# A change to a kernel

A Trainium2 kernel in Tile for eight cores. Each change is traced through the code before it is run; then its result is given, and at the end why.

## The inputs

From the reference program:

~~~python
D_MODEL = 1024
BATCH = 1
SEQ = 512
DEPTH = 1
N_HEADS = 8
HEAD_DIM = 64
ATTN_WIDTH = N_HEADS * HEAD_DIM
Q_BLOCK = 128
CONV_WIDTH = D_MODEL // 2
CONV_KERNEL = 31
N_EXPERTS = 32
TOP_K = 4
D_EXPERT = D_MODEL
SWIGLU_LIMIT = 7.0
SWIGLU_ALPHA = 1.702
MOE_BLOCK = 128
RMS_EPS = 1e-5
LN_EPS = 1e-5
N_MOD = 6
COL_SIZES = (CONV_WIDTH, CONV_WIDTH,
             ATTN_WIDTH, ATTN_WIDTH, ATTN_WIDTH,
             N_HEADS,
             D_MODEL, D_MODEL)
IN_COLS = sum(COL_SIZES)
kernel_name = "hybrid_conv_fox_moe_block"
_drawn_inputs = setup_float32
def setup_float32(seed: int = 0) -> dict:
    key = jax.random.key(0)
    ks = jax.random.split(key, 24)
    f32 = jnp.float32
    L, D = DEPTH, D_MODEL
    def nrm(k, shape, fan_in, mult=1.0):
        return jax.random.normal(k, shape, f32) * (mult * fan_in ** -0.5)
    return {
        "x": jax.random.normal(ks[0], (BATCH, SEQ, D), f32),
        "c": jax.random.normal(ks[1], (BATCH, D), f32),
        "w_ada": nrm(ks[2], (L, D, N_MOD * D), D, 0.5),
        "b_ada": 0.02 * jax.random.normal(ks[3], (L, N_MOD * D), f32),
        "norm1_g": 1.0 + 0.05 * jax.random.normal(ks[4], (L, D), f32),
        "w_in": nrm(ks[5], (L, D, IN_COLS), D),
        "b_forget": jax.random.uniform(ks[6], (L, N_HEADS), f32, 1.0, 4.0),
        "conv_w": nrm(ks[7], (L, CONV_KERNEL, CONV_WIDTH), CONV_KERNEL),
        "conv_b": 0.02 * jax.random.normal(ks[8], (L, CONV_WIDTH), f32),
        "conv_ln_g": 1.0 + 0.05 * jax.random.normal(ks[9], (L, CONV_WIDTH), f32),
        "conv_ln_b": 0.02 * jax.random.normal(ks[10], (L, CONV_WIDTH), f32),
        "w_conv_out": nrm(ks[11], (L, CONV_WIDTH, D), CONV_WIDTH),
        "w_attn_out": nrm(ks[12], (L, ATTN_WIDTH, D), ATTN_WIDTH),
        "w_out": nrm(ks[13], (L, D, D), D),
        "norm2_g": 1.0 + 0.05 * jax.random.normal(ks[14], (L, D), f32),
        "w_router": nrm(ks[15], (L, D, N_EXPERTS), D),
        "b_router": 0.01 * jax.random.normal(ks[16], (L, N_EXPERTS), f32),
        "w_exp_in": nrm(ks[17], (L, N_EXPERTS, D, 2 * D_EXPERT), D),
        "b_exp_in": 0.02 * jax.random.normal(ks[18], (L, N_EXPERTS, 2 * D_EXPERT), f32),
        "w_exp_out": nrm(ks[19], (L, N_EXPERTS, D_EXPERT, D), D_EXPERT),
        "b_exp_out": 0.02 * jax.random.normal(ks[20], (L, N_EXPERTS, D), f32),
        "final_g": 1.0 + 0.05 * jax.random.normal(ks[21], (D,), f32),
    }
def setup_float32(seed=0):
    import zlib
    import numpy as np
    out = dict(_drawn_inputs(seed))
    spreads = {}
    factors = {'norm1_g': 4.135,
     'conv_b': 6.753,
     'conv_ln_g': 5.32,
     'conv_ln_b': 23.459,
     'b_router': 14.196,
     'b_exp_in': 8.0,
     'b_exp_out': 24.911,
     'norm2_g': 3.296}
    for name, (base, spread) in spreads.items():
        noise = np.random.default_rng([zlib.crc32(name.encode()), seed]).standard_normal(out[name].shape)
        drawn = base * np.exp(spread * noise) if base else spread * noise
        out[name] = __import__('jax').numpy.asarray(drawn.astype(out[name].dtype))
    for name, factor in factors.items():
        out[name] = (out[name] * factor).astype(out[name].dtype)
    return out
def setup_inputs():
    return {k: jnp.asarray(v).astype(jnp.bfloat16) for k, v in setup_float32(0).items()}
~~~

## The kernel

This version passes the check below.

~~~python
import ml_dtypes
import numpy as np
import concourse.bass as bass
from concourse import mybir
BF = mybir.dt.bfloat16
F32 = mybir.dt.float32
AF = mybir.ActivationFunctionType
OP = mybir.AluOpType
AX = mybir.AxisListType
GROUPS = [list(range(8))]
AXES = ("core_a", "core_b", "hbm")
P = 128
DBG = None
WARM1 = 6
SMAX = float(1.0 / (1.0 + np.exp(-1.702 * 7.0)))
def input_shard_spec():
    return {
        "w_ada": (None, None, AXES),
        "b_ada": (None, AXES),
        "b_forget": (None, AXES),
        "conv_w": (None, None, AXES),
        "conv_b": (None, AXES),
        "w_exp_in": (None, AXES, None, None),
        "b_exp_in": (None, AXES, None),
        "w_exp_out": (None, AXES, None, None),
    }
def _constants():
    i = np.arange(P)
    ident = np.eye(P)
    neg = np.where(i[None, :] > i[:, None], -1e30, 0.0)
    tri = (i[:, None] <= i[None, :]).astype(np.float32)
    ones = np.ones((P, P))
    iota = np.broadcast_to((i + 1.0)[None, :], (P, P))
    ident2 = (i[:, None] % 64 == np.arange(64)[None, :]).astype(np.float32)
    sel = (16 * np.arange(4)[None, :, None] + (i % 16)[:, None, None] == np.arange(64)[None, None, :]).reshape(P, 256)
    return np.concatenate([ident, neg, tri, ones, iota, ident2, sel], 1).astype(ml_dtypes.bfloat16)
def kernel(tc, ins, outs):
    nc = tc.nc
    dbg = DBG or (lambda *a: None)
    V, A, T, G, Y = nc.vector, nc.scalar, nc.tensor, nc.gpsimd, nc.sync
    cdram = nc.inline_tensor(_constants(), "kconst")
    pid = nc.sync.partition_id()
    gpid = nc.gpsimd.partition_id()
    from contextlib import ExitStack
    with ExitStack() as st:
        cp = st.enter_context(tc.tile_pool(name="const", bufs=1))
        ps = st.enter_context(tc.tile_pool(name="ps", bufs=8, space=bass.MemoryType.PSUM))
        sched = st.enter_context(tc.manual_schedule())
        wp = st.enter_context(tc.tile_pool(name="wexp", bufs=14))
        stage = ExitStack()
        p1 = stage.enter_context(tc.tile_pool(name="p1", bufs=1))
        def bank(dt=F32):
            return ps.tile([P, 512] if dt == F32 else [P, 1024], dt, tag="b", name="b")
        def chunk(name, dt=BF):
            return wp.tile([P, 4096] if dt == BF else [P, 2048], dt, tag="w", name=name)
        def after(dma, *insts):
            for i in insts:
                tc.add_manual_dep(dma.ins, i.ins.name, mybir.DependencyInfo(mybir.DependencyClass.Sync, mybir.DependencyReason.DATA), reason="queue pacing")
            return dma
        A.preload_act_table_set("natural_log_exp_and_others")
        mTt = cp.tile([P, 8, 6], F32, name="mT")
        rcc = p1.tile([P, 4, 64], BF, name="rcc")
        rca = p1.tile([P, 4, 64], BF, name="rca")
        rg = p1.tile([P, 8, 2, 64], BF, name="rg")
        hall = cp.tile([P, 4, 1024], BF, name="hall")
        gl = cp.tile([P, 4, 4], F32, name="gl")
        ex1 = ExitStack()
        cc = ex1.enter_context(tc.collective(replica_groups=GROUPS, shared_outs=[mTt[:], rcc[:], rca[:], rg[:], hall[:], gl[:]], sems=6))
        def send(i, dst, src, **k):
            inc = cc.remote_dma_broadcast_einops(dst, src, remote_sem=cc.sems[i], **k)
            return lambda: cc.wait_inc(cc.sems[i], inc, acquire=[dst])
        c8 = cp.tile([P, 8], BF, name="c8")
        A.dma_start(out=c8[:], in_=ins["c"][0].rearrange("(k p) -> p k", p=P))
        wada = []
        for h in range(2):
            t = chunk("wada")[:, 0:3072].rearrange("p (k f) -> p k f", k=4)
            Y.dma_start(out=t, in_=ins["w_ada"][0, 512 * h:512 * (h + 1), :].rearrange("(k p) f -> p k f", p=P))
            wada.append(t)
        kc = cp.tile([P, 960], BF, name="kc")
        A.dma_start(out=kc[:], in_=cdram[:, :])
        ident, neg, tri, ones, iota = (kc[:, 128 * j:128 * (j + 1)] for j in range(5))
        ident2 = kc[:, 640:704]
        sel64 = kc[:, 704:960].rearrange("p (q f) -> p q f", q=4)
        xt = chunk("xt").rearrange("p (t d) -> p t d", t=4)
        xr = ins["x"][0].rearrange("(t p) d -> p t d", p=P)
        for t in range(4):
            Y.dma_start(out=xt[:, t], in_=xr[:, t])
        ones32 = cp.tile([P, P], F32, name="ones32")
        G.memset(ones32[:], 1.0)
        bada = cp.tile([P, 6], BF, name="bada")
        G.dma_start(out=bada[:], in_=ins["b_ada"][0].rearrange("(k p) -> p k", p=P))
        vecs = cp.tile([16, P], BF, name="vecs")
        G.dma_start(out=vecs[0:8], in_=ins["norm1_g"][:, :].rearrange("o (k p) -> (o k) p", p=P))
        G.dma_start(out=vecs[8:16], in_=ins["norm2_g"][:, :].rearrange("o (k p) -> (o k) p", p=P))
        cb = p1.tile([64, 1], BF, name="cb")
        G.dma_start(out=cb[:], in_=ins["conv_b"][:, :].rearrange("o p -> p o"))
        bfg = p1.tile([P, 1], BF, name="bfg")
        G.dma_start(out=bfg[:], in_=ins["b_forget"][:, :].to_broadcast([P, 1]))
        lnv = p1.tile([8, P], BF, name="lnv")
        G.dma_start(out=lnv[0:4].rearrange("q (r p) -> q r p", p=16), in_=ins["conv_ln_g"][0].rearrange("(r q p) -> q r p", q=4, p=16))
        G.dma_start(out=lnv[4:8].rearrange("q (r p) -> q r p", p=16), in_=ins["conv_ln_b"][0].rearrange("(r q p) -> q r p", q=4, p=16))
        cwv = p1.tile([16, P], BF, name="cwv")
        G.memset(cwv[:], 0.0)
        cwr = ins["conv_w"][0]
        G.dma_start(out=cwv[0:16, 0:64], in_=cwr[0:31:2, :])
        G.dma_start(out=cwv[0:15, 64:128], in_=cwr[1:31:2, :])
        ck = chunk("wz")
        cs_ = chunk("ws")
        cg = chunk("wg")
        kf = lambda t, o, n: t[:, o:o + 8 * n].rearrange("p (k f) -> p k f", k=8)
        wzq, wzu, wzv, wzg0 = kf(ck, 0, P), kf(ck, 1024, P), kf(ck, 2048, 65), kf(ck, 2568, P)
        wsq, wsl, wsu, wzg1 = kf(cs_, 0, P), kf(cs_, 1024, P), kf(cs_, 2048, P), kf(cs_, 3072, P)
        wsv, wsg0, wsg1 = kf(cg, 0, 65), kf(cg, 520, P), kf(cg, 1544, P)
        win = ins["w_in"][0].rearrange("(k p) f -> p k f", p=P)
        win_dmas = []
        for t, dst, src, n in ((wzq, 0, 1024, 64), (wzq, 64, 1536, 64), (wzv, 64, 2560, 1), (wzv, 0, 2048, 64), (wzu, 64, 512, 64), (wzu, 0, 0, 64),
                               (wzg0, 0, 2568, 128), (wzg1, 0, 3592, 128)):
            win_dmas.append(Y.dma_start(out=t[:, :, dst:dst + n], in_=win[:, :, bass.ds(pid * n + src, n)]))
        def branch_weights(name):
            t = chunk(name).rearrange("p (q d) -> p q d", q=4)
            d = []
            for q in range(4):
                d.append(Y.dma_start(out=t[:, q], in_=ins[name][0].rearrange("(r q p) d -> q r p d", q=4, p=16)[q]))
            return t, d
        wcv, wcv_d = branch_weights("w_conv_out")
        wat, wat_d = branch_weights("w_attn_out")
        wo, wo_d = [], []
        for h in range(2):
            t = chunk("wo").rearrange("p (k d) -> p k d", k=4)
            wo_d.append(Y.dma_start(out=t, in_=ins["w_out"][0, 512 * h:512 * (h + 1)].rearrange("(k p) d -> p k d", p=P)))
            wo.append(t)
        w1t, w2t, exp_d = [], [], []
        for e in range(4):
            w1 = ins["w_exp_in"][0, e].rearrange("(k p) f -> p k f", p=P)
            w2 = ins["w_exp_out"][0, e].rearrange("(k p) f -> p k f", p=P)
            pieces = {}
            for h in range(2):
                for g in range(2):
                    t = chunk("w1").rearrange("p (k f) -> p k f", k=8)
                    c0 = g * 1024 + h * 512
                    exp_d.append((Y, t, w1[:, :, c0:c0 + 512]))
                    pieces[h, g] = t
            w1t.append(pieces)
            l2 = []
            for h in range(2):
                t = chunk("w2").rearrange("p (k f) -> p k f", k=4)
                exp_d.append((Y, t, w2[:, 4 * h:4 * h + 4, :]))
                l2.append(t)
            w2t.append(l2)
        exp_i = iter(exp_d)
        def load(n, *gate):
            for _ in range(n):
                _y, t, src = next(exp_i)
                d = Y.dma_start(out=t, in_=src)
                if gate:
                    after(d, *gate)
        ec = cp.tile([P, 8], F32, name="ec")
        A.activation(ec[:], c8[:], AF.Exp, scale=-1.0)
        V.tensor_scalar(ec[:], ec[:], 1.0, None, OP.add)
        V.reciprocal(ec[:], ec[:])
        V.tensor_tensor(ec[:], ec[:], c8[:], OP.mult)
        sT = cp.tile([P, 8, 2], BF, name="sT")
        V.tensor_copy(sT[:, :, 0], ec[:])
        V.tensor_tensor(sT[:, :, 1], ec[:], sT[:, :, 0], OP.subtract)
        i32 = cp.tile([P, P], F32, name="i32")
        V.tensor_copy(i32[:], ident)
        pm = bank()
        for h in range(2):
            for j in range(6):
                c = 12 * h + 2 * j
                for k in range(4):
                    T.matmul(pm[:, c:c + 2], wada[h][:, k, 128 * j:128 * (j + 1)], sT[:, 4 * h + k], start=(k == 0), stop=(k == 3))
        m6 = cp.tile([P, 6], F32, name="m6")
        V.tensor_reduce(m6[:], pm[:, 0:24].rearrange("p (h j t) -> p j h t", h=2, t=2), AX.XY, OP.add)
        im6 = V.tensor_add(m6[:], m6[:], bada[:])
        after(win_dmas[0], im6)
        send(0, mTt[:], m6[:], repeat="R p f -> S p R f")()
        mT = mTt[:].rearrange("p r f -> p (r f)")
        sh1, sc1, g1, sh2, sc2, g2 = (mT[:, 8 * j:8 * j + 8] for j in range(6))
        def warm(n):
            b = bank()
            for _ in range(n):
                T.matmul(b[:], ident, kc[:, 0:512], start=True, stop=True)
        xT = chunk("xT").rearrange("p (k f) -> p k f", k=8)
        ss = p1.tile([P, 4], F32, name="ss")
        junkA = p1.tile([P, 1024], BF, name="junkA", tag="t1")
        junkV = p1.tile([P, 1024], BF, name="junkV", tag="t2")
        for t in range(4):
            b = bank(BF)
            for k in range(8):
                T.transpose(b[:, 128 * k:128 * (k + 1)], xt[:, t, 128 * k:128 * (k + 1)], ident)
            (A.copy if t in (1, 3) else V.tensor_copy)(xT[:, :, 128 * t:128 * (t + 1)], b[:].rearrange("p (k f) -> p k f", k=8))
            if t in (0, 2):
                A.activation(junkA[:], xt[:, t], AF.Square, accum_out=ss[:, t:t + 1])
            elif t == 1:
                V.scalar_tensor_tensor(junkV[:], xt[:, t], 1.0, xt[:, t], OP.mult, OP.mult, accum_out=ss[:, t:t + 1])
        A.activation(junkA[:], xt[:, 3], AF.Square, accum_out=ss[:, 3:4])
        b = bank(BF)
        T.transpose(b[:, 0:16], vecs[:], ident[0:16, 0:16])
        T.transpose(b[:, 24:40], cwv[:], ident[0:16, 0:16])
        vT = cp.tile([P, 40], F32, name="vT")
        V.tensor_copy(vT[:, 0:16], b[:, 0:16])
        V.tensor_copy(vT[:, 24:40], b[:, 24:40])
        lnT, cwT = vT[:, 16:24], vT[:, 24:40]
        warm(WARM1)
        a1 = cp.tile([P, 8], F32, name="a1")
        V.scalar_tensor_tensor(a1[:], sc1, 1.0, vT[:, 0:8], OP.add, OP.mult)
        a2 = cp.tile([P, 8], F32, name="a2")
        shb = cp.tile([P, 8], BF, name="shb")
        shw = p1.tile([P, 8, P], BF, name="shw", tag="t3")
        A.copy(shb[:], sh1)
        A.copy(shw[:], sh1.unsqueeze(2).to_broadcast([P, 8, P]))
        for k in range(8):
            V.tensor_scalar(wsq[:, k], wzq[:, k], a1[:, k:k + 1], None, OP.mult)
        V.tensor_scalar(ss[:], ss[:], 1.0 / 1024, 1e-5, OP.mult, OP.add)
        A.activation(ss[:], ss[:], AF.Ln)
        rs1 = p1.tile([P, 4], F32, name="rs1")
        A.activation(rs1[:], ss[:], AF.Exp, scale=-0.5)
        for k in range(8):
            V.tensor_scalar(wsv[:, k], wzv[:, k], a1[:, k:k + 1], None, OP.mult)
        dgr = p1.tile([P, 4, P], F32, name="dgr", tag="dgr", bufs=2)
        for t in range(4):
            V.tensor_scalar(dgr[:, t], i32[:], rs1[:, t:t + 1], None, OP.mult)
        for k in range(8):
            V.scalar_tensor_tensor(wsl[:, k], wzq[:, k], a1[:, k:k + 1], wsq[:, k], OP.mult, OP.subtract)
        for k in range(8):
            A.activation(wsu[:, k], wzu[:, k], AF.Copy, scale=a1[:, k:k + 1])
        tri32 = cp.tile([P, P], F32, name="tri32")
        G.tensor_copy(tri32[:], tri)
        vh = p1.tile([P, 4, P], BF, name="vh")
        G.memset(vh[:], 1.0)
        vl = p1.tile([P, 4, P], BF, name="vl")
        G.memset(vl[:], 0.0)
        apad = p1.tile([P, 544], BF, name="apad")
        G.memset(apad[:], 0.0)
        cbf = p1.tile([64, 1], F32, name="cbf")
        G.tensor_copy(cbf[:], cb[:])
        G.tensor_scalar(a2[:], sc2, 1.0, None, OP.add)
        G.tensor_tensor(a2[:], a2[:], vT[:, 8:16], OP.mult)
        wd = p1.tile([P, 16, 64], BF, name="wd")
        zb = cp.tile([P, 4], F32, name="zb")
        nzb = cp.tile([P, 4], F32, name="nzb")
        def zmm(b, w, start, stop):
            for k in range(8):
                T.matmul(b[:], w[:, k], xT[:, k], start=(start and k == 0), stop=(stop and k == 7))
        def zbias(wr_):
            b = bank()
            for k in range(8):
                T.matmul(b[:, 0:1], wr_[:, k], shb[:, k:k + 1], start=(k == 0), stop=(k == 7))
            return b
        bq = bank()
        zmm(bq, wsq, True, False)
        b0 = zbias(wzq)
        pvb = bank()
        for k in range(8):
            T.matmul(pvb[:, 0:65], shw[:, k], wzv[:, k], start=(k == 0), stop=(k == 7))
        pv = bank()
        for t in range(4):
            for k in range(8):
                T.matmul(pv[:, 65 * t:65 * t + 65], xT[:, k, 128 * t:128 * (t + 1)], wsv[:, k], start=(k == 0), stop=(k == 7))
        prs = bank()
        T.matmul(prs[:], ones32[:], dgr[:].rearrange("p t f -> p (t f)"), start=True, stop=True)
        zmm(bq, wsl, False, True)
        rsb = p1.tile([P, 512], F32, name="rsb")
        vb = p1.tile([P, 65], F32, name="vb")
        V.tensor_copy(zb[:, 0:1], b0[:, 0:1])
        V.tensor_copy(vb[:], pvb[:, 0:65])
        V.tensor_add(vb[:, 64:65], vb[:, 64:65], bfg[:])
        vf = p1.tile([P, 4, 65], F32, name="vf")
        for t in range(4):
            V.scalar_tensor_tensor(vf[:, t], pv[:, 65 * t:65 * t + 65], rs1[:, t:t + 1], vb[:], OP.mult, OP.add)
        fa = p1.tile([P, 4], F32, name="fa")
        fl = p1.tile([P, 4], F32, name="fl")
        V.tensor_copy(fl[:].unsqueeze(2), vf[:, :, 64:65])
        A.activation(fa[:], fl[:], AF.Abs)
        A.activation(fa[:], fa[:], AF.Exp, scale=-1.0)
        A.activation(fa[:], fa[:], AF.Ln, bias=1.0)
        ls = p1.tile([P, 4], F32, name="ls")
        V.scalar_tensor_tensor(ls[:], fl[:], 0.0, fa[:], OP.min, OP.subtract)
        A.copy(rsb[:], prs[:])
        pf = bank()
        T.matmul(pf[:, 0:4], tri32[:], ls[:], start=True, stop=False)
        for t in range(1, 4):
            T.matmul(pf[:, t:4], ones32[:], ls[:, 0:4 - t], start=False, stop=(t == 3))
        b1_ = zbias(wzu)
        bu = bank()
        zmm(bu, wsu, True, True)
        for k in range(8):
            A.activation(wsg0[:, k], wzg0[:, k], AF.Copy, scale=a1[:, k:k + 1])
        tq = p1.tile([P, 512], F32, name="zt", tag="zt", bufs=3)
        HI = p1.tile([P, 512], BF, name="HI")
        LO = p1.tile([P, 512], BF, name="LO")
        kh = p1.tile([64, 512], BF, name="kh")
        kl = p1.tile([64, 512], BF, name="kl")
        nf = p1.tile([P, 4], F32, name="nf")
        nf3 = p1.tile([P, 4, 3], BF, name="nf3")
        rem = p1.tile([P, 4], F32, name="rem")
        V.tensor_tensor(tq[:], bq[:], rsb[:], OP.mult)
        A.activation(HI[:], tq[:], AF.Identity, bias=zb[:, 0:1])
        V.tensor_scalar(nf[:], pf[:, 0:4], -8.0, None, OP.mult)
        V.tensor_copy(nf3[:, :, 0], nf[:])
        V.tensor_sub(rem[:], nf[:], nf3[:, :, 0])
        V.tensor_copy(nf3[:, :, 1], rem[:])
        V.tensor_sub(nf3[:, :, 2], rem[:], nf3[:, :, 1])
        G.tensor_copy(vh[:, :, 0:64], vf[:, :, 0:64])
        G.tensor_tensor(vl[:, :, 0:64], vf[:, :, 0:64], vh[:, :, 0:64], OP.subtract)
        G.tensor_tensor(wd[:], ident2.unsqueeze(1).to_broadcast([P, 16, 64]), cwT.unsqueeze(2).to_broadcast([P, 16, 64]), OP.mult)
        bf_ = bank(BF)
        for t in range(4):
            T.transpose(bf_[0:3, 128 * t:128 * (t + 1)], nf3[:, t, :], ident)
        fr = p1.tile([3, 512], BF, name="fr")
        V.scalar_tensor_tensor(LO[:], tq[:], zb[:, 0:1], HI[:], OP.add, OP.subtract)
        A.copy(fr[:], bf_[0:3, 0:512])
        V.tensor_copy(kh[:], HI[64:128])
        V.tensor_copy(kl[:], LO[64:128])
        V.tensor_copy(zb[:, 1:2], b1_[:, 0:1])
        V.tensor_scalar(nzb[:, 1:2], b1_[:, 0:1], -1.0, None, OP.mult)
        tu = p1.tile([P, 512], F32, name="zt", tag="zt", bufs=3)
        V.tensor_tensor(tu[:], bu[:], rsb[:], OP.mult)
        for k in range(8):
            G.tensor_scalar(wsg1[:, k], wzg1[:, k], a1[:, k:k + 1], None, OP.mult)
        sg = p1.tile([P, 512], F32, name="sg", tag="t4")
        A.activation(sg[64:128], tu[64:128], AF.Exp, scale=-1.0, bias=nzb[64:128, 1:2])
        A.activation(sg[64:128], sg[64:128], AF.Ln, bias=1.0)
        A.activation(sg[0:64], sg[64:128], AF.Exp, scale=-1.0)
        brb = p1.tile([64, 32], BF, name="brb")
        G.dma_start(out=brb[:], in_=ins["b_router"][:, :].to_broadcast([64, 32]))
        wr = p1.tile([P, 8, 32], BF, name="wr")
        G.dma_start(out=wr[:], in_=ins["w_router"][0].rearrange("(k p) f -> p k f", p=P))
        b2 = p1.tile([32, 1024], BF, name="b2")
        G.dma_start(out=b2[:], in_=ins["b_exp_out"][0])
        fgb = cp.tile([64, 1024], BF, name="fgb")
        G.dma_start(out=fgb[:], in_=ins["final_g"][:].unsqueeze(0).to_broadcast([64, 1024]))
        b1 = cp.tile([P, 2048], BF, name="b1")
        for e in range(4):
            G.dma_start(out=b1[32 * e:32 * e + 1], in_=ins["b_exp_in"][0, e:e + 1, :])
        sh2r = p1.tile([64, 1024], F32, name="sh2r", tag="t6")
        def rows(src, dst, m):
            out = []
            for h in range(2):
                dg = p1.tile([P, 4, P], F32, name="dg", tag="dgr", bufs=2)
                for k in range(4):
                    G.tensor_scalar(dg[:, k], i32[:], src[:, 4 * h + k:4 * h + k + 1], None, OP.mult)
                out.append((dg, dst, m, h))
            return out
        def rows_mm(r):
            for dg, dst, m, h in r:
                b = bank()
                T.matmul(b[0:m, :], ones32[:, 0:m], dg[:].rearrange("p k f -> p (k f)"), start=True, stop=True)
                A.copy(dst[0:m, 512 * h:512 * (h + 1)], b[0:m, :])
        rsh = rows(sh2, sh2r, 64)
        sbs, pes = [], []
        for i in range(4):
            n = 128 * (i + 1)
            q0 = slice(128 * i, n)
            sb = bank()
            T.matmul(sb[:, 0:n], HI[0:64, q0], kh[:, 0:n], start=True, stop=False)
            T.matmul(sb[:, 0:n], LO[0:64, q0], kh[:, 0:n], start=False, stop=False)
            T.matmul(sb[:, 0:n], HI[0:64, q0], kl[:, 0:n], start=False, stop=False)
            T.matmul(sb[:, 128 * i:n], ident, neg, start=False, stop=False)
            T.matmul(sb[:, 0:n], ones[0:3, :], fr[:, 0:n], start=False, stop=True)
            sbs.append(sb)
        nm = p1.tile([P, 4], F32, name="nm")
        for i in range(4):
            n = 128 * (i + 1)
            V.tensor_reduce(nm[:, i:i + 1], sbs[i][:, 0:n], AX.X, OP.max)
            V.tensor_scalar(nm[:, i:i + 1], nm[:, i:i + 1], -0.125, None, OP.mult)
            pe = p1.tile([P, 512], BF, name=f"pe{i}", tag=f"pe{i}")
            A.activation(pe[:, 0:n], sbs[i][:, 0:n], AF.Exp, bias=nm[:, i:i + 1], scale=0.125)
            pes.append(pe)
            if i == 1:
                V.scalar_tensor_tensor(apad[0:64, 30:542], tu[0:64], zb[0:64, 1:2], sg[0:64], OP.add, OP.mult)
                V.tensor_copy(apad[64:128, 29:541], apad[0:64, 30:542])
        b2_ = zbias(wzg0)
        V.tensor_scalar(nzb[:, 2:3], b2_[:, 0:1], -1.0, None, OP.mult)
        bg0 = bank()
        zmm(bg0, wsg0, True, True)
        pat = bank()
        ptbs = []
        for i in range(4):
            n = 128 * (i + 1)
            pt = bank(BF)
            for kb in range(i + 1):
                T.transpose(pt[:, 128 * kb:128 * (kb + 1)], pes[i][:, 128 * kb:128 * (kb + 1)], ident)
            ptb = p1.tile([P, 512], BF, name=f"ptb{i}", tag=f"ptb{i}")
            V.tensor_copy(ptb[:, 0:n], pt[:, 0:n])
            ptbs.append(ptb)
        pc = bank()
        for m in range(16):
            T.matmul(pc[0:64, :], wd[:, m], apad[:, 2 * m:2 * m + 512], start=(m == 0), stop=(m == 15))
        for i in range(4):
            q0 = slice(128 * i, 128 * (i + 1))
            for kb in range(i + 1):
                T.matmul(pat[:, q0], vh[:, kb, :], ptbs[i][:, 128 * kb:128 * (kb + 1)], start=(kb == 0), stop=False)
            for kb in range(i + 1):
                T.matmul(pat[:, q0], vl[:, kb, :], ptbs[i][:, 128 * kb:128 * (kb + 1)], start=False, stop=(kb == i))
        b3_ = zbias(wzg1)
        bg1 = bank()
        zmm(bg1, wsg1, True, True)
        sndc = p1.tile([64, 8, 64], BF, name="sndc")
        snda = p1.tile([64, 8, 64], BF, name="snda")
        isc = V.tensor_scalar(sndc[:], pc[0:64, :].rearrange("p (s f) -> p s f", s=8), cbf[:], None, OP.add)
        rcp = p1.tile([64, 512], F32, name="rcp", tag="t5")
        A.activation(rcp[:], pat[64:128, :], AF.Ln)
        A.activation(rcp[:], rcp[:], AF.Exp, scale=-1.0)
        isa = V.tensor_tensor(snda[:].rearrange("p s f -> p (s f)"), pat[0:64, :], rcp[:], OP.mult)
        dbg("sndc", sndc)
        dbg("snda", snda)
        sgt = p1.tile([P, 8, 2, 64], BF, name="sgt")
        V.tensor_scalar(nzb[:, 3:4], b3_[:, 0:1], -1.0, None, OP.mult)
        for w, bg in ((0, bg0), (1, bg1)):
            tg = p1.tile([P, 512], F32, name="zt", tag="zt", bufs=3)
            V.tensor_tensor(tg[:], bg[:], rsb[:], OP.mult)
            A.activation(tg[:], tg[:], AF.Exp, scale=-1.0, bias=nzb[:, 2 + w:3 + w])
            A.activation(tg[:], tg[:], AF.Ln, bias=1.0)
            A.activation(sgt[:, :, w, :], tg[:].rearrange("p (s f) -> p s f", s=8), AF.Exp, scale=-1.0)
        b = bank(BF)
        T.transpose(b[:, 0:8], lnv[:], ident[0:8, 0:8])
        V.tensor_copy(vT[:, 16:24], b[:, 0:8])
        load(1)
        load(3, isa)
        wc = send(1, rcc[:], sndc[:], rearrange="R (q p) S f -> S (R p) q f", sizes={"q": 4})
        wa = send(2, rca[:], snda[:], rearrange="R (q p) S f -> S (R p) q f", sizes={"q": 4})
        wc()
        wa()
        send(3, rg[:], sgt[:], rearrange="R p S g f -> S p R g f")()
        rows_mm(rsh)
        pmu = bank()
        for r in range(4):
            T.matmul(pmu[:, 0:64], ones, rcc[:, r, :], start=(r == 0), stop=(r == 3))
        mu = p1.tile([P, 64], F32, name="mu")
        V.tensor_scalar(mu[:], pmu[:, 0:64], 1.0 / 512, None, OP.mult)
        cen = p1.tile([P, 4, 64], F32, name="cen", tag="ptb0")
        V.tensor_tensor(cen[:], rcc[:], mu[:].unsqueeze(1).to_broadcast([P, 4, 64]), OP.subtract)
        sq = p1.tile([P, 4, 64], BF, name="sq")
        A.activation(sq[:], cen[:], AF.Square)
        for r in range(4):
            T.matmul(pmu[:, 64:128], ones, sq[:, r, :], start=(r == 0), stop=(r == 3))
        pao = bank()
        for d in range(8):
            for r in range(4):
                T.matmul(pao[:, 64 * d:64 * (d + 1)], wat[:, r, 128 * d:128 * (d + 1)], rca[:, r, :], start=(r == 0), stop=(r == 3))
        g2b = cp.tile([P, 1024], F32, name="g2b")
        rg2 = rows(g2, g2b, P)
        V.tensor_tensor(cen[:], cen[:], lnT[:, 0:4].unsqueeze(2).to_broadcast([P, 4, 64]), OP.mult)
        rl = p1.tile([P, 64], F32, name="rl")
        V.tensor_scalar(rl[:], pmu[:, 64:128], 1.0 / 512, 1e-5, OP.mult, OP.add)
        A.activation(rl[:], rl[:], AF.Ln)
        A.activation(rl[:], rl[:], AF.Exp, scale=-0.5)
        V.tensor_tensor(cen[:], cen[:], rl[:].unsqueeze(1).to_broadcast([P, 4, 64]), OP.mult)
        V.tensor_tensor(cen[:], cen[:], lnT[:, 4:8].unsqueeze(2).to_broadcast([P, 4, 64]), OP.add)
        el = p1.tile([P, 4, 64], F32, name="el", tag="ptb1")
        A.activation(el[:], cen[:], AF.Exp, scale=-1.0)
        A.activation(el[:], el[:], AF.Ln, bias=1.0)
        A.activation(el[:], el[:], AF.Exp, scale=-1.0)
        act = p1.tile([P, 4, 64], BF, name="act")
        V.tensor_tensor(act[:], el[:], cen[:], OP.mult)
        wr32 = p1.tile([P, 8, 32], F32, name="wr32")
        G.tensor_copy(wr32[:], wr[:])
        wra = p1.tile([P, 8, 32], F32, name="wra")
        G.tensor_tensor(wra[:], wr32[:], a2[:].unsqueeze(2).to_broadcast([P, 8, 32]), OP.mult)
        shr = p1.tile([P, 8, 64], F32, name="shr", tag="dgr", bufs=2)
        G.tensor_copy(shr[:], sh2.unsqueeze(2).to_broadcast([P, 8, 64]))
        xoT = p1.tile([P, 8, 64], F32, name="xoT")
        G.tensor_copy(xoT[:], xT[:, :, bass.ds(gpid * 64, 64)])
        ga2 = p1.tile([P, 8], F32, name="ga2")
        G.tensor_tensor(ga2[:], g1, a2[:], OP.mult)
        xa = p1.tile([P, 8, 64], F32, name="xa", tag="t5")
        G.tensor_tensor(xa[:], xoT[:], a2[:].unsqueeze(2).to_broadcast([P, 8, 64]), OP.mult)
        rows_mm(rg2)
        pco = bank()
        for d in range(8):
            for r in range(4):
                T.matmul(pco[:, 64 * d:64 * (d + 1)], wcv[:, r, 128 * d:128 * (d + 1)], act[:, r, :], start=(r == 0), stop=(r == 3))
        plb = bank()
        for k in range(8):
            T.matmul(plb[0:64, 0:32], shr[:, k, :], wr32[:, k, :], start=(k == 0), stop=(k == 7))
        m1 = p1.tile([P, 8, 64], F32, name="m1", tag="t1")
        m2 = p1.tile([P, 8, 64], F32, name="m2", tag="t2")
        mix = p1.tile([P, 8, 64], BF, name="mix", tag="pe0")
        V.tensor_tensor(m2[:], pao[:].rearrange("p (d f) -> p d f", d=8), rg[:, :, 1, :], OP.mult)
        V.tensor_tensor(m1[:], pco[:].rearrange("p (d f) -> p d f", d=8), rg[:, :, 0, :], OP.mult)
        V.tensor_add(mix[:], m1[:], m2[:])
        dbg("mix", mix)
        lb = p1.tile([64, 32], F32, name="lb")
        V.tensor_add(lb[:], plb[0:64, 0:32], brb[:])
        x2 = p1.tile([P, 8, 64], F32, name="x2", tag="t4")
        ub = p1.tile([P, 8, 64], BF, name="ub", tag="pe1")
        sq2 = p1.tile([P, 8, 64], BF, name="sq2", tag="pe2")
        for h in range(4):
            px = bank()
            for d in (2 * h, 2 * h + 1):
                for k in range(8):
                    T.matmul(px[:, 64 * d - 128 * h:64 * (d + 1) - 128 * h], wo[k // 4][:, k % 4, 128 * d:128 * (d + 1)], mix[:, k, :], start=(k == 0), stop=(k == 7))
            for d in (2 * h, 2 * h + 1):
                pd = px[:, 64 * d - 128 * h:64 * (d + 1) - 128 * h]
                V.scalar_tensor_tensor(x2[:, d], pd, g1[:, d:d + 1], xoT[:, d], OP.mult, OP.add)
                V.scalar_tensor_tensor(ub[:, d], pd, ga2[:, d:d + 1], xa[:, d], OP.mult, OP.add)
            A.activation(sq2[:, 2 * h:2 * h + 2], x2[:, 2 * h:2 * h + 2], AF.Square)
        pr = bank()
        for d in range(8):
            T.matmul(pr[0:64, 0:1], sq2[:, d, :], ones[:, 0:1], start=(d == 0), stop=(d == 7))
        put = bank(BF)
        for k in range(8):
            T.transpose(put[0:64, 128 * k:128 * (k + 1)], ub[:, k, :], ident)
        r2 = p1.tile([64, 1], F32, name="r2")
        V.tensor_scalar(r2[:], pr[0:64, 0:1], 1.0 / 1024, 1e-5, OP.mult, OP.add)
        A.activation(r2[:], r2[:], AF.Ln)
        A.activation(r2[:], r2[:], AF.Exp, scale=-0.5)
        h2s = p1.tile([64, 1024], BF, name="h2s")
        ih2 = V.scalar_tensor_tensor(h2s[:], put[0:64, :], r2[:], sh2r[:], OP.mult, OP.add)
        wh = send(4, hall[:], h2s[:], repeat="R (q p) f -> S (R p) q f", sizes={"q": 4})
        pl = bank()
        for k in range(8):
            T.matmul(pl[0:64, 0:32], x2[:, k, :], wra[:, k, :], start=(k == 0), stop=(k == 7))
        lg = p1.tile([64, 32], F32, name="lg")
        V.scalar_tensor_tensor(lg[:], pl[0:64, 0:32], r2[:], lb[:], OP.mult, OP.add)
        m8 = p1.tile([64, 8], F32, name="m8")
        V.max(m8[:], lg[:])
        nmx = p1.tile([64, 1], F32, name="nmx")
        V.tensor_scalar(nmx[:], m8[:, 0:1], -1.0, None, OP.mult)
        eg = p1.tile([64, 32], F32, name="egt")
        A.activation(eg[:], lg[:], AF.Exp, bias=nmx[:])
        A.preload_act_table_set("sigmoid_and_others")
        gs = p1.tile([64, 1], F32, name="gs")
        V.scalar_tensor_tensor(eg[:], lg[:], m8[:, 3:4], eg[:], OP.is_ge, OP.mult, accum_out=gs[:])
        V.reciprocal(gs[:], gs[:])
        gate = cp.tile([64, 32], F32, name="gate")
        igate = V.tensor_scalar(gate[:], eg[:], gs[:], None, OP.mult)
        load(2, igate)
        load(18)
        dbg("gate", gate)
        wgl = send(5, gl[:], gate[:], rearrange="R (q p) (S e) -> S (R p) q e", sizes={"q": 4, "e": 4})
        wh()
        wgl()
        ex1.close()
        x2t = cp.tile([64, 1024], F32, name="x2t")
        x2hl = cp.tile([64, 2, 1024], BF, name="x2hl")
        b = bank()
        T.transpose(b[0:32, 0:64], gate[:], i32[0:64, 0:64])
        gT = p1.tile([32, 64], BF, name="gT")
        V.tensor_copy(gT[:], b[0:32, 0:64])
        for h in range(2):
            c = slice(512 * h, 512 * (h + 1))
            b = bank()
            T.matmul(b[0:64, :], gT[:], b2[:, c], start=True, stop=True)
            V.tensor_tensor(x2t[:, c], b[0:64, :], g2b[0:64, c], OP.mult)
            b = bank()
            for k in range(4):
                T.transpose(b[0:64, 128 * k:128 * (k + 1)], x2[:, 4 * h + k, :], i32[:])
            V.tensor_add(x2t[:, c], x2t[:, c], b[0:64, :])
        stage.close()
        mp = st.enter_context(tc.tile_pool(name="moe", bufs=1, reuse_waits="tile"))
        ind = mp.tile([P, 16], BF, name="ind")
        V.tensor_scalar(ind[:], gl[:].rearrange("p q e -> p (q e)"), 0.0, None, OP.is_gt)
        pp = bank()
        T.matmul(pp[:, 0:16], tri, ind[:], start=True, stop=False)
        for t in range(1, 4):
            T.matmul(pp[:, 4 * t:16], ones, ind[:, 0:16 - 4 * t], start=False, stop=(t == 3))
        pos = mp.tile([P, 4, 4], F32, name="pos")
        V.tensor_tensor(pos[:].rearrange("p q e -> p (q e)"), pp[:, 0:16], ind[:], OP.mult)
        dbg("pos", pos)
        ybs, sts, xgs, sgs = [], [], [], []
        yp = mp.tile([P, 4, 1024], BF, name="yp")
        ysum = mp.tile([P, 4, 1024], BF, name="ysum")
        def gather(e):
            S = mp.tile([P, 4, P], BF, name="S", tag="S", bufs=2)
            Sg = mp.tile([P, 4, P], BF, name="Sg", tag="Sg", bufs=2)
            for q in range(4):
                V.tensor_scalar(S[:, q], iota, pos[:, q, e:e + 1], None, OP.is_equal)
            for q in range(4):
                G.tensor_scalar(Sg[:, q], S[:, q], gl[:, q, e:e + 1], None, OP.mult)
            xg = mp.tile([P, 8, P], BF, name="xg", tag="xg", bufs=2)
            for h in range(2):
                b = bank()
                for j in range(4):
                    d = 4 * h + j
                    for q in range(4):
                        T.matmul(b[:, 128 * j:128 * (j + 1)], hall[:, q, 128 * d:128 * (d + 1)], S[:, q], start=(q == 0), stop=(q == 3))
                A.copy(xg[:, 4 * h:4 * h + 4], b[:].rearrange("p (j f) -> p j f", j=4))
            sgs.append(Sg)
            xgs.append(xg)
        def expert(e, between):
            Sg = sgs[e]
            xg = xgs[e]
            hm = mp.tile([P, 8, P], BF, name="hm", tag="hm", bufs=2)
            for h in range(2):
                pg, pu = bank(), bank()
                for g, pp_ in ((0, pg), (1, pu)):
                    w = w1t[e][h, g]
                    for j in range(4):
                        o = pp_[:, 128 * j:128 * (j + 1)]
                        c0 = g * 1024 + h * 512 + 128 * j
                        T.matmul(o, b1[32 * e:32 * e + 1, c0:c0 + 128], ones[32 * e:32 * e + 1, :], start=True, stop=False, tile_position=(32 * e, 0))
                        for k in range(8):
                            T.matmul(o, w[:, k, 128 * j:128 * (j + 1)], xg[:, k], start=False, stop=(k == 7))
                sg_ = mp.tile([P, 512], F32, name="sg_", tag="sg_", bufs=2)
                A.activation(sg_[:], pg[:], AF.Sigmoid, scale=1.702)
                gm = mp.tile([P, 512], F32, name="gm", tag="gm", bufs=2)
                V.tensor_scalar(gm[:], pg[:], 7.0, None, OP.min)
                V.scalar_tensor_tensor(gm[:], sg_[:], SMAX, gm[:], OP.min, OP.mult)
                um = mp.tile([P, 512], F32, name="um", tag="um", bufs=2)
                V.tensor_scalar(um[:], pu[:], 7.0, -7.0, OP.min, OP.max)
                V.scalar_tensor_tensor(hm[:, 4 * h:4 * h + 4].rearrange("p j f -> p (j f)"), um[:], 1.0, gm[:], OP.add, OP.mult)
            b = bank(BF)
            for q in range(4):
                T.transpose(b[:, 128 * q:128 * (q + 1)], Sg[:, q], ident)
            sT_ = mp.tile([P, 4, P], BF, name=f"ST{e}")
            A.copy(sT_[:], b[:, 0:512].rearrange("p (q f) -> p q f", q=4))
            sts.append(sT_)
            between()
            yb = mp.tile([P, 1024], BF, name=f"yb{e}")
            for c in range(2):
                cs = slice(512 * c, 512 * (c + 1))
                b = bank()
                for f in range(8):
                    T.matmul(b[:], hm[:, f, :], w2t[e][f // 4][:, f % 4, cs], start=(f == 0), stop=(f == 7))
                V.tensor_tensor(yb[:, cs], b[:], g2b[:, cs], OP.mult)
            ybs.append(yb)
        def combine(dst, es, extra=None):
            for c in range(2):
                cs = slice(512 * c, 512 * (c + 1))
                for q in range(4):
                    b = bank()
                    if extra is not None:
                        T.matmul(b[:], ident, extra[:, q, cs], start=True, stop=False)
                    for e in es:
                        T.matmul(b[:], sts[e][:, q], ybs[e][:, cs], start=(e == es[0] and extra is None), stop=(e == es[-1]))
                    if q % 2:
                        V.tensor_copy(dst[:, q, cs], b[:])
                    else:
                        A.copy(dst[:, q, cs], b[:])
        gather(0)
        expert(0, lambda: gather(1))
        expert(1, lambda: gather(2))
        expert(2, lambda: gather(3))
        G.tensor_copy(x2hl[:, 0], x2t[:])
        G.tensor_tensor(x2hl[:, 1], x2t[:], x2hl[:, 0], OP.subtract)
        expert(3, lambda: combine(ysum, [0, 1, 2]))
        A.preload_act_table_set("natural_log_exp_and_others")
        combine(yp, [3], ysum)
        pz = [bank(), bank()]
        for c in range(2):
            for w in range(2):
                T.matmul(pz[c][0:64, :], ident[0:64, 0:64], x2hl[:, w, 512 * c:512 * (c + 1)], start=(w == 0), stop=False)
        rcq = chunk("rcq").rearrange("p (q f) -> p q f", q=4)
        with tc.collective(replica_groups=GROUPS, shared_outs=[rcq], sems=1) as cc:
            inc = cc.remote_dma_broadcast_einops(rcq, yp[:], remote_sem=cc.sems[0], rearrange="R (S p) q f -> S (R p) q f", sizes={"p": 16})
            cc.wait_inc(cc.sems[0], inc, acquire=[rcq])
        s3 = mp.tile([64, 2], F32, name="s3")
        jk = mp.tile([64, 1024], BF, name="jk")
        for c in range(2):
            for q in range(4):
                T.matmul(pz[c][0:64, :], sel64[:, q, :], rcq[:, q, 512 * c:512 * (c + 1)], start=False, stop=(q == 3))
            A.activation(jk[:, 512 * c:512 * (c + 1)], pz[c][0:64, :], AF.Square, accum_out=s3[:, c:c + 1])
        s4 = mp.tile([64, 1], F32, name="s4")
        V.tensor_add(s4[:], s3[:, 0:1], s3[:, 1:2])
        V.tensor_scalar(s4[:], s4[:], 1.0 / 1024, 1e-5, OP.mult, OP.add)
        A.activation(s4[:], s4[:], AF.Ln)
        A.activation(s4[:], s4[:], AF.Exp, scale=-0.5)
        ob = mp.tile([64, 1024], BF, name="ob")
        for c in range(2):
            cs = slice(512 * c, 512 * (c + 1))
            V.scalar_tensor_tensor(ob[:, cs], pz[c][0:64, :], s4[:], fgb[:, cs], OP.mult, OP.mult)
        oall = chunk("oall").rearrange("p (q f) -> p q f", q=4)
        with tc.collective(replica_groups=GROUPS, shared_outs=[oall], sems=1) as cc:
            inc = cc.remote_dma_broadcast_einops(oall, ob[:], remote_sem=cc.sems[0], repeat="R (q p) f -> S (R p) q f", sizes={"q": 4})
            cc.wait_inc(cc.sems[0], inc, acquire=[oall])
        o = outs[0][0].rearrange("(r q p) f -> r p q f", q=4, p=16)
        for r in range(8):
            (Y if r % 2 else A).dma_start(out=o[r], in_=oall[16 * r:16 * (r + 1)])
~~~

## The check

Each version is built for the chip and then run in the instruction-level simulator with its race detector on. The run must end, and the outputs must be finite and agree with the reference within bounds. A version can fail by a data race, a semaphore race, a deadlock, NaN or inf, wrong values, a read of memory that it has not written, or a refusal by the build. The simulator fills memory that was never written with NaN and refuses most reads of bytes that still belong to an earlier tile. Tile gives a tile its slot at its first write; tiles of one tag take their slots in the order in which the code first writes them, while other ready work may be reordered; a deadlock over slots is found when the kernel is built.

## Change 1, to the kernel above

~~~diff
--- before.py
+++ after.py
@@ -329,9 +329,13 @@
         G.dma_start(out=wr[:], in_=ins["w_router"][0].rearrange("(k p) f -> p k f", p=P))
         b2 = p1.tile([32, 1024], BF, name="b2")
         G.dma_start(out=b2[:], in_=ins["b_exp_out"][0])
+        rowsel = cp.tile([P, 4, P], BF, name="rowsel")
+        for e in range(4):
+            G.tensor_copy(rowsel[:, e], ident[:, 32 * e:32 * e + 1].to_broadcast([P, P]))
         fgb = cp.tile([64, 1024], BF, name="fgb")
         G.dma_start(out=fgb[:], in_=ins["final_g"][:].unsqueeze(0).to_broadcast([64, 1024]))
         b1 = cp.tile([P, 2048], BF, name="b1")
+        G.memset(b1[:], 0.0)
         for e in range(4):
             G.dma_start(out=b1[32 * e:32 * e + 1], in_=ins["b_exp_in"][0, e:e + 1, :])
         sh2r = p1.tile([64, 1024], F32, name="sh2r", tag="t6")
@@ -557,13 +561,25 @@
         T.matmul(pp[:, 0:16], tri, ind[:], start=True, stop=False)
         for t in range(1, 4):
             T.matmul(pp[:, 4 * t:16], ones, ind[:, 0:16 - 4 * t], start=False, stop=(t == 3))
+        pk = bank()
+        for t in range(4):
+            T.matmul(pk[:, 0:4], ones, ind[:, 4 * t:4 * t + 4], start=(t == 0), stop=(t == 3))
+        cnt = mp.tile([1, 8], mybir.dt.int32, name="cnt")
+        V.tensor_scalar(cnt[0:1, 0:4], pk[0:1, 0:4], 1.0, 128.0, OP.max, OP.min)
         pos = mp.tile([P, 4, 4], F32, name="pos")
         V.tensor_tensor(pos[:].rearrange("p q e -> p (q e)"), pp[:, 0:16], ind[:], OP.mult)
         dbg("pos", pos)
         ybs, sts, xgs, sgs = [], [], [], []
         yp = mp.tile([P, 4, 1024], BF, name="yp")
         ysum = mp.tile([P, 4, 1024], BF, name="ysum")
+        def shapes():
+            for e in range(4):
+                n = nc.values_load(cnt[0:1, e:e + 1], engines=[mybir.EngineType.PE], min_val=1, max_val=128)
+                T.move_shape([T.shape_register(e)], [[(1, n)]])
+        def dyn(ap, e):
+            return ap.shape_from_register(T.shape_register(e))
         def gather(e):
+            cut = (lambda a: dyn(a, e)) if e else (lambda a: a)
             S = mp.tile([P, 4, P], BF, name="S", tag="S", bufs=2)
             Sg = mp.tile([P, 4, P], BF, name="Sg", tag="Sg", bufs=2)
             for q in range(4):
@@ -576,7 +592,7 @@
                 for j in range(4):
                     d = 4 * h + j
                     for q in range(4):
-                        T.matmul(b[:, 128 * j:128 * (j + 1)], hall[:, q, 128 * d:128 * (d + 1)], S[:, q], start=(q == 0), stop=(q == 3))
+                        T.matmul(cut(b[:, 128 * j:128 * (j + 1)]), hall[:, q, 128 * d:128 * (d + 1)], cut(S[:, q]), start=(q == 0), stop=(q == 3))
                 A.copy(xg[:, 4 * h:4 * h + 4], b[:].rearrange("p (j f) -> p j f", j=4))
             sgs.append(Sg)
             xgs.append(xg)
@@ -591,9 +607,9 @@
                     for j in range(4):
                         o = pp_[:, 128 * j:128 * (j + 1)]
                         c0 = g * 1024 + h * 512 + 128 * j
-                        T.matmul(o, b1[32 * e:32 * e + 1, c0:c0 + 128], ones[32 * e:32 * e + 1, :], start=True, stop=False, tile_position=(32 * e, 0))
+                        T.matmul(dyn(o, e), b1[:, c0:c0 + 128], dyn(rowsel[:, e], e), start=True, stop=False)
                         for k in range(8):
-                            T.matmul(o, w[:, k, 128 * j:128 * (j + 1)], xg[:, k], start=False, stop=(k == 7))
+                            T.matmul(dyn(o, e), w[:, k, 128 * j:128 * (j + 1)], dyn(xg[:, k], e), start=False, stop=(k == 7))
                 sg_ = mp.tile([P, 512], F32, name="sg_", tag="sg_", bufs=2)
                 A.activation(sg_[:], pg[:], AF.Sigmoid, scale=1.702)
                 gm = mp.tile([P, 512], F32, name="gm", tag="gm", bufs=2)
@@ -631,6 +647,7 @@
                     else:
                         A.copy(dst[:, q, cs], b[:])
         gather(0)
+        shapes()
         expert(0, lambda: gather(1))
         expert(1, lambda: gather(2))
         expert(2, lambda: gather(3))
~~~

### Trace

1. The hunks in order.
   - Hunk 1a adds `rowsel`, a `cp` tile of [128, 4, 128] BF (1024 bytes per partition), filled by four GpSimd copies of one `ident` column.
   - Hunk 1b adds `G.memset(b1[:], 0.0)` before the four row DMAs.
   - Hunk 2a adds PSUM tile `pk`, tag "b", with four matmuls, and `cnt`, [1, 8] int32 in `mp`, of which columns 0:4 are written.
   - Hunk 2b adds `shapes()`, which loads a PE value and a shape register for each expert, and `dyn()`. In `gather`, `cut` is the identity for e = 0.
   - Hunk 3 puts `cut` on the output and moving operand of the gather matmuls.
   - Hunk 4 makes the bias matmul contract over 128 rows of `b1` with `rowsel[:, e]`, and drops `tile_position`. Bias and weight matmuls take `dyn` outputs and moving operands.
   - Hunk 5 calls `shapes()` after `gather(0)`.

2. Does `rowsel` select the right bias row? `ident[:, 32 * e:32 * e + 1].to_broadcast([P, P])` is 1 on partition 32e and 0 elsewhere, in every column. For e = 0 that is partition 0, for e = 2 partition 64, for e = 3 partition 96. With `b1[:, c0:c0 + 128]` stationary, the product at feature f, token t is b1[32e, c0+f]. The DMA puts expert e's bias at `b1[32 * e:32 * e + 1]`. The other rows are multiplied by zero and must not be NaN, and `G.memset(b1[:], 0.0)` writes them. Memset and DMA overlap in tracked bytes of one tile, so Tile orders them. The values agree.

3. Are the GpSimd operands legal? `ident` is a slice of `kc` in SBUF, and `rowsel` and `b1` are in SBUF, so the new GpSimd work touches no PSUM. `kc` is loaded by the earlier ACT DMA, before its first reader.

4. Does the extra 1024 bytes fit? The total is close, so it is added in bytes, each tile rounded to 32.
   - `wexp`: 14 × 8192 = 114688.
   - `cp`: `mT` 192, `hall` 8192, `gl` 64, `c8` 32, `kc` 1920, `ones32` 512, `bada` 32, `vecs` 256, `ec` 32, `sT` 32, `i32` 512, `m6` 32, `vT` 160, `a1`, `a2`, `shb` 96, `tri32` 512, `zb`, `nzb` 64, `rowsel` 1024, `fgb` 2048, `b1` 4096, `g2b` 4096, `gate` 128, `x2t` 4096, `x2hl` 4096, which gives 32224.
   - `p1`, first part: `rcc`, `rca`, `rg` 3072; `cb`, `bfg` 64; `lnv`, `cwv` 512; `ss`, `rs1` 64; t1, t2, t3 6144; dgr 4096; `vh`, `vl` 2048; `apad` 1088; `cbf` 32; `wd` 2048; `rsb` 2048; `vb` 288; `vf` 1056; `fa`, `fl`, `ls` 96; zt 6144; `HI`, `LO`, `kh`, `kl` 4096; `nf`, `nf3`, `rem` 96; `fr` 1024. This is 34016.
   - `p1`, second part: t4 2048, `brb` 64, `wr` 512, `b2` 2048, t6 4096, `nm` 32, pe 4096, ptb 4096, `sndc`, `snda` 2048, t5 2048, `sgt` 2048, `mu` 256, `sq` 512, `rl` 256, `act` 512, `wr32`, `wra` 2048, `xoT` 2048, `ga2` 32, `lb` 128, `r2` 32, `h2s` 2048, `lg` through `gs` 352, `gT` 128. This is 31488, so `p1` is 65504.
   - Total: 114688 + 32224 + 65504 = 212416. The Trainium skill's SBUF page gives about 208 KiB usable, about 212,800 bytes, which leaves about 400. The sum fits narrowly. `cnt` comes after `stage.close()`, where `mp` holds about 57.5 thousand bytes, below `p1`.

5. Is `cnt` right? `pk[:, 0:4]` sums `ind` over partitions through `ones` and over q through t = 0..3. Each of its rows holds the count for each local expert. `V.tensor_scalar(cnt[0:1, 0:4], pk[0:1, 0:4], 1.0, 128.0, OP.max, OP.min)` clips to 1..128 and writes int32; integers this small are exact. `values_load` reads columns 0 to 3 only, so the unwritten columns 4:8 are never read. The minimum of 1 avoids an empty pattern. Whether the builder accepts `move_shape` with `[[(1, n)]]` is not visible in the printed lines.

6. Do positions fit a prefix? `pos` is the inclusive running count times `ind`, and `iota` begins at 1. The tokens of expert e therefore occupy slots 0 to n-1, and cutting to n columns keeps all real tokens. With 512 tokens, four picks and 32 experts there are about 2048 assignments, averaging 64 per expert. An n of 128 everywhere would need 4096 assignments, so n is below 128 for many experts. Take n = 64 as an illustration.

7. What does `gather(0)` leave? `cut` is the identity, so all 4 × 128 columns of each bank are written, and `xg` is whole. No unwritten byte is read here.

8. What does `expert(0)` write and read? For h = 0, `pg` is a new tile of tag "b" with 8 slots. Long before this point the eight banks have been reused many times, so its slot last carried another tile. The writes for j = 0 are `T.matmul(dyn(o, e), b1[:, c0:c0 + 128], ...)` and eight more through `dyn(o, e)`. With n = 64 they reach columns 0:64. For j = 1 they reach 128:192, and for j = 3 they reach 384:448. Columns 64:128, 192:256, 320:384 and 448:512 receive nothing. The same holds for `pu`.

9. Are those columns read? `A.activation(sg_[:], pg[:], AF.Sigmoid, scale=1.702)` reads all 512. So do `V.tensor_scalar(gm[:], pg[:], 7.0, None, OP.min)` and the `um` line on `pu[:]`. No memset or full-width matmul to `pg` or `pu` comes between `bank()` and these reads. `start=True` does not fill them either: by the Trainium skill's PSUM page it clears has-written bits over the zero region and leaves the bytes as they were. The read meets bytes that still belong to the bank's previous tile.

10. Would the stale columns matter numerically? They become rows n..127 of the second matmul's output `yb`. `S` and `Sg` have zeros there, so `sts[e]` multiplies those rows by 0, which hides finite leftovers. A bank last used as BF and read as F32 could hold a NaN pattern, and 0 × NaN stays NaN. The check refuses the stale read itself, before the masking happens.

11. Does `gather(1)` repeat it? `T.matmul(cut(b[:, 128 * j:128 * (j + 1)]), ...)` writes n columns of each 128, then `A.copy(xg[:, 4 * h:4 * h + 4], b[:]...)` copies the whole bank. The pattern is the same, but it is reached after the first reads of `expert(0)`. Later matmuls use `dyn(xg[:, k], e)` and stay in the prefix.

12. Are accumulation and ordering sound otherwise? Bias and weight matmuls for one `o` use the same register, so their columns match. The next j's `start=True` clears the bits of finished groups only, as columns are disjoint and each group closes before the next opens. PE reads registers set by `shapes()` earlier on its own stream, and no register is rewritten. `pk` is read by one Vector instruction and then released, so eight slots suffice.

13. Weighing. Bias selection, count, space and accumulation hold on the printed lines. The fault that every schedule meets is the full-width read of a partly written PSUM bank, first at `A.activation(sg_[:], pg[:], ...)` in the first expert whose count is below 128, and in `gather(1)` beyond that. Behind it stand a possible NaN from a reinterpreted bank and the unseen builder rules for shape registers. The forecast is a refused read of another tile's leftover bytes.

Verdict before the run: it reads memory that it has not written, or goes out of bounds (chance of passing: 24 in 100).

### Result

The version read memory that it had not written, or went out of bounds.

~~~text
concourse.bass_interp.WorkerFailure: Worker process crashed during simulation: 1 (exit code 1), 2 (exit code 1), 3 (exit code 1), 4 (exit code 1), 5 (exit code 1), 6 (exit code 1), 7 (exit code 1), 8 (exit code 1)
Worker 1 raised RuntimeError: Attempt to read data for psum tensor b_1210 (id: 56) accessed memory that's potentially conflicting with
- b_320 (line 53, id: 7)
- b_656 (line 53, id: 26)
- b_905 (line 53, 
~~~

## Trying a fix

Steps 8 and 9 found it: `b_1210`, id 56, is by bank order likely a `pg` or `pu` of `expert(0)`; `b_320`, `b_656` and `b_905` (list cut) owned its slot earlier. Each group's first matmul must write full width, in step 11's `gather` too; later matmuls stay cut.

~~~diff
--- before.py
+++ after.py
@@ -580,5 +580,5 @@
             return ap.shape_from_register(T.shape_register(e))
         def gather(e):
-            cut = (lambda a: dyn(a, e)) if e else (lambda a: a)
+            cut = lambda a, q: dyn(a, e) if e and q else a
             S = mp.tile([P, 4, P], BF, name="S", tag="S", bufs=2)
             Sg = mp.tile([P, 4, P], BF, name="Sg", tag="Sg", bufs=2)
@@ -593,5 +593,5 @@
                     d = 4 * h + j
                     for q in range(4):
-                        T.matmul(cut(b[:, 128 * j:128 * (j + 1)]), hall[:, q, 128 * d:128 * (d + 1)], cut(S[:, q]), start=(q == 0), stop=(q == 3))
+                        T.matmul(cut(b[:, 128 * j:128 * (j + 1)], q), hall[:, q, 128 * d:128 * (d + 1)], cut(S[:, q], q), start=(q == 0), stop=(q == 3))
                 A.copy(xg[:, 4 * h:4 * h + 4], b[:].rearrange("p (j f) -> p j f", j=4))
             sgs.append(Sg)
@@ -608,5 +608,5 @@
                         o = pp_[:, 128 * j:128 * (j + 1)]
                         c0 = g * 1024 + h * 512 + 128 * j
-                        T.matmul(dyn(o, e), b1[:, c0:c0 + 128], dyn(rowsel[:, e], e), start=True, stop=False)
+                        T.matmul(o, b1[:, c0:c0 + 128], rowsel[:, e], start=True, stop=False)
                         for k in range(8):
                             T.matmul(dyn(o, e), w[:, k, 128 * j:128 * (j + 1)], dyn(xg[:, k], e), start=False, stop=(k == 7))
~~~

The full-width first matmuls write all 512 columns of `pg`, `pu` and the gather banks. Tails hold the bias or exact zeros, stay finite, and meet zero rows of `sts[e]`. No tile or byte is added. The remaining risk is a fault that the refusal hid: the handling of shape registers in later experts, or a race on `cnt`. The repaired fault is plain, so passing is likely. Chance of passing: 80 in 100.

The patched version passed the check.

The passing run confirms that the refused read is gone and that no later fault stops the check; the patched version was not run on a chip. It tested the edits in `gather` and in `expert` together, so neither is proven alone. The patch cures the fault and gives up the cut on each bias matmul and on the q = 0 gather matmuls of experts 1 to 3. "Each group's first matmul must write full width" is too strong: an earlier full-width write to the same tile also serves.

## Why change 1 failed

The deciding rule is the check's: the simulator refuses most reads of bytes that still belong to an earlier tile. Before the change, full-width outputs wrote all four 128-column blocks of each such bank ahead of its readers.

On a chip the failing version is likely unharmed (not run): token columns at or beyond n meet zero columns of `S`, and finite leftovers vanish.

The trace in hindsight. Steps 8 and 9 decided it.

Step 10 is false in "A bank last used as BF and read as F32 could hold a NaN pattern". The upper half of such a word is a bf16 value; if that is finite, its exponent is not all ones, so the F32 word is finite too. Step 13 repeats the error in "a possible NaN from a reinterpreted bank".

Step 5 left open whether the builder takes `move_shape`; the run reached simulation, so it does. Step 6 used n = 64 as an illustration; every core's worker crashed, so a count below 128 likely occurs on each. Which read came first, asserted in step 13, is not settled by the message.

To carry over. When a matmul's output is cut to a run-time count, check that every reader of that PSUM tile is cut too, or that every column it reads was written in that same tile before the read; `start=True` fills nothing outside the output.
